# A change to a kernel

A Trainium2 kernel in Tile for eight cores. Each change is traced through the code before it is run; then its result is given, and at the end why.

## The reference

~~~python
import jax, jax.numpy as jnp
from jax import lax
import numpy as np
D_MODEL = 1024
BATCH = 1
SEQ = 2048
DEPTH = 1
HEAD_DIM = 64
N_Q_HEADS = 8
N_KV_HEADS = 2
GROUP = N_Q_HEADS // N_KV_HEADS
ATTN_WIDTH = N_Q_HEADS * HEAD_DIM
KV_WIDTH = N_KV_HEADS * HEAD_DIM
WINDOW = 128
BLOCK = 128
ROT_DIM = HEAD_DIM // 4
ROPE_THETA = 500000.0
CONV_WIDTH = D_MODEL - ATTN_WIDTH
CONV_K = 3
MIX_WIDTH = ATTN_WIDTH + CONV_WIDTH
IN_SPLITS = [ATTN_WIDTH, KV_WIDTH, KV_WIDTH, ATTN_WIDTH,
             CONV_WIDTH, CONV_WIDTH, CONV_WIDTH, CONV_WIDTH]
IN_WIDTH = sum(IN_SPLITS)
EPS = 1e-5
kernel_name = "hybrid_swa_sink_shortconv_block"
def rms_norm(x, g):
    xf = x.astype(jnp.float32)
    y = xf * lax.rsqrt(jnp.mean(xf * xf, axis=-1, keepdims=True) + EPS)
    return (y * g.astype(jnp.float32)).astype(x.dtype)
def partial_rope(t, pos):
    half = ROT_DIM // 2
    inv_freq = ROPE_THETA ** (-jnp.arange(0, ROT_DIM, 2, dtype=jnp.float32) / ROT_DIM)
    ang = pos.astype(jnp.float32)[:, None] * inv_freq[None, :]
    cos = jnp.cos(ang)[None, :, None, :]
    sin = jnp.sin(ang)[None, :, None, :]
    rot = t[..., :ROT_DIM].astype(jnp.float32)
    x1, x2 = rot[..., :half], rot[..., half:]
    r = jnp.concatenate([x1 * cos - x2 * sin, x2 * cos + x1 * sin], axis=-1)
    return jnp.concatenate([r.astype(t.dtype), t[..., ROT_DIM:]], axis=-1)
def sliding_window_sink_attention(q, k, v, sinks):
    B, S, _, D = q.shape
    nb = S // BLOCK
    qb = q.reshape(B, nb, BLOCK, N_KV_HEADS, GROUP, D)
    kb = k.reshape(B, nb, BLOCK, N_KV_HEADS, D)
    vb = v.reshape(B, nb, BLOCK, N_KV_HEADS, D)
    pad = ((0, 0), (1, 0), (0, 0), (0, 0), (0, 0))
    kk = jnp.concatenate([jnp.pad(kb, pad)[:, :-1], kb], axis=2)
    vv = jnp.concatenate([jnp.pad(vb, pad)[:, :-1], vb], axis=2)
    scale = 1.0 / np.sqrt(D)
    s = jnp.einsum('bnqkgd,bnskd->bnkgqs', qb, kk,
                   preferred_element_type=jnp.float32) * scale
    qi = jnp.arange(BLOCK)[:, None]
    kj = jnp.arange(2 * BLOCK)[None, :]
    delta = qi + BLOCK - kj
    band = (delta >= 0) & (delta < WINDOW)
    valid = (jnp.arange(nb)[:, None] * BLOCK + kj - BLOCK) >= 0
    mask = (band[None] & valid[:, None, :])[None, :, None, None]
    s = jnp.where(mask, s, -jnp.inf)
    sink = sinks.astype(jnp.float32).reshape(N_KV_HEADS, GROUP)[None, None, :, :, None, None]
    m = jnp.maximum(jnp.max(s, axis=-1, keepdims=True), sink)
    p = jnp.exp(s - m)
    denom = jnp.sum(p, axis=-1, keepdims=True) + jnp.exp(sink - m)
    prob = (p / denom).astype(v.dtype)
    o = jnp.einsum('bnkgqs,bnskd->bnqkgd', prob, vv,
                   preferred_element_type=jnp.float32)
    return o.reshape(B, S, N_Q_HEADS * D).astype(q.dtype)
def causal_short_conv(u, w):
    S = u.shape[1]
    up = jnp.pad(u, ((0, 0), (CONV_K - 1, 0), (0, 0)))
    y = w[0] * up[:, 0:S]
    for j in range(1, CONV_K):
        y = y + w[j] * up[:, j:j + S]
    return y
def setup_float32(seed: int = 0) -> dict:
    key = jax.random.key(0)
    ks = jax.random.split(key, 8)
    f32 = jnp.float32
    x = jax.random.normal(ks[0], (BATCH, SEQ, D_MODEL), f32)
    norm_g = 1.0 + 0.02 * jax.random.normal(ks[1], (D_MODEL,), f32)
    w_in = jax.random.normal(ks[2], (D_MODEL, IN_WIDTH), f32) * D_MODEL ** -0.5
    sinks = 0.5 * jax.random.normal(ks[3], (N_Q_HEADS,), f32)
    conv_w = jax.random.normal(ks[4], (CONV_K, CONV_WIDTH), f32) * CONV_K ** -0.5
    w_out = jax.random.normal(ks[5], (MIX_WIDTH, D_MODEL), f32) * MIX_WIDTH ** -0.5
    final_g = 1.0 + 0.02 * jax.random.normal(ks[6], (D_MODEL,), f32)
    return {"x": x, "norm_g": norm_g, "w_in": w_in, "sinks": sinks,
            "conv_w": conv_w, "w_out": w_out, "final_g": final_g}
def reference_float32(x, norm_g, w_in, sinks, conv_w, w_out, final_g):
    B, S, _ = x.shape
    pos = jnp.arange(S, dtype=jnp.int32)
    h = x
    for _ in range(DEPTH):
        xn = rms_norm(h, norm_g)
        proj = jnp.einsum('bsd,de->bse', xn, w_in)
        offs = list(np.cumsum(IN_SPLITS)[:-1])
        q, k, v, g_attn, b_gate, c_gate, h_in, g_conv = jnp.split(proj, offs, axis=-1)
        q = partial_rope(q.reshape(B, S, N_Q_HEADS, HEAD_DIM), pos)
        k = partial_rope(k.reshape(B, S, N_KV_HEADS, HEAD_DIM), pos)
        v = v.reshape(B, S, N_KV_HEADS, HEAD_DIM)
        attn = sliding_window_sink_attention(q, k, v, sinks)
        y_attn = attn * jax.nn.silu(g_attn)
        y_conv = b_gate * causal_short_conv(c_gate * h_in, conv_w)
        y_conv = y_conv * jax.nn.silu(g_conv)
        mix = jnp.concatenate([y_attn, y_conv], axis=-1)
        h = h + jnp.einsum('bse,ed->bsd', mix, w_out)
    return rms_norm(h, final_g)
_drawn_inputs = setup_float32
def setup_float32(seed=0):
    import zlib
    import numpy as np
    out = dict(_drawn_inputs(seed))
    spreads = {}
    factors = {'norm_g': 3.397, 'sinks': 64.0, 'final_g': 7.503}
    for name, (base, spread) in spreads.items():
        noise = np.random.default_rng([zlib.crc32(name.encode()), seed]).standard_normal(out[name].shape)
        drawn = base * np.exp(spread * noise) if base else spread * noise
        out[name] = __import__('jax').numpy.asarray(drawn.astype(out[name].dtype))
    for name, factor in factors.items():
        out[name] = (out[name] * factor).astype(out[name].dtype)
    return out
def setup_inputs():
    return {k: jnp.asarray(v).astype(jnp.bfloat16) for k, v in setup_float32(0).items()}
def reference(**inputs):
    out = reference_float32(**{k: v.astype(jnp.float32) for k, v in inputs.items()})
    return jax.tree.map(lambda v: v.astype(jnp.bfloat16), out)
~~~

## The kernel

This version passes the check below.

~~~python
import numpy as np
import ml_dtypes
from contextlib import ExitStack
from concourse import bass, mybir
from concourse.libnrt import PhysicalAddress, logical_to_physical_core_id
from concourse.replica_groups import get_dma_mask_from_physical
BF = mybir.dt.bfloat16
F32 = mybir.dt.float32
ALU = mybir.AluOpType
ACT = mybir.ActivationFunctionType
ET = mybir.EngineType
SEQ, D, NCORE = 2048, 1024, 8
TOK = SEQ // NCORE
KC = D // 128
QC, KCOL, VC, GA, BG, CG, HI, GC = 0, 512, 640, 768, 1280, 1792, 2304, 2816
EPS = 1e-5
NEG = -1e30
def input_shard_spec():
    return {"x": (None, ("core_a", "core_b", "hbm"), None)}
def _tables():
    freq = 500000.0 ** (-np.arange(0, 16, 2, dtype=np.float32) / 16.0)
    rope = np.zeros((NCORE, 128, 2, TOK), np.float32)
    flag = np.ones((NCORE, 128, 1), np.float32)
    flag[0] = 0.0
    for c in range(NCORE):
        pos = (c * TOK + np.arange(TOK)).astype(np.float32)
        ang = pos[None, :] * freq[:, None].astype(np.float32)
        rope[c, :, 0, :] = 1.0
        for h in range(2):
            rope[c, h * 64 : h * 64 + 8, 0] = np.cos(ang)
            rope[c, h * 64 + 8 : h * 64 + 16, 0] = np.cos(ang)
            rope[c, h * 64 : h * 64 + 8, 1] = -np.sin(ang)
            rope[c, h * 64 + 8 : h * 64 + 16, 1] = np.sin(ang)
    quads = (np.arange(128)[:, None] % 32 == np.arange(128)[None, :] % 32).astype(np.float32)
    return rope, flag, quads
def _phys(rank_base, rank):
    return logical_to_physical_core_id(rank_base + rank)
def _route(arm, dst_rank, engines=16):
    base = arm.logical - arm.logical % 8
    dst = _phys(base, dst_rank)
    mask = get_dma_mask_from_physical(int(arm) % 128, dst)
    bits = [b for b in range(16) if mask >> b & 1][:engines]
    pa = PhysicalAddress.from_phys(dst, node_id=arm.node_id_4)
    return dict(pid=pa.pnc, routing_id=pa.rid, dma_engine_mask=sum(1 << b for b in bits))
def _sent_by(arm, src_rank):
    base = arm.logical - arm.logical % 8
    full = bin(get_dma_mask_from_physical(_phys(base, src_rank), int(arm) % 128)).count("1")
    return min(full, 8) if src_rank in FAR else full
NEAR, FAR = (0, 1, 2, 3), (4, 5, 6, 7)
def kernel(tc, ins, outs):
    nc = tc.nc
    x, w_in, w_out = ins["x"], ins["w_in"], ins["w_out"]
    norm_g, sinks, conv_w, final_g = ins["norm_g"], ins["sinks"], ins["conv_w"], ins["final_g"]
    xr = x.rearrange("o s d -> (o s) d")
    outr = outs[0].rearrange("o s d -> (o s) d")
    bf = ml_dtypes.bfloat16
    rope_np, flag_np, quad_np = _tables()
    rope_d = nc.inline_tensor(rope_np.astype(bf), name="ropetab")
    flag_d = nc.inline_tensor(flag_np, name="flagtab")
    quad_d = nc.inline_tensor(quad_np, name="quadtab")
    with ExitStack() as st:
        cst = st.enter_context(tc.tile_pool(name="cst", bufs=1))
        wk = st.enter_context(tc.tile_pool(name="wk", bufs=2))
        ps = st.enter_context(tc.tile_pool(name="ps", bufs=8, space=bass.MemoryType.PSUM))
        def bank(dt=F32):
            return ps.tile([128, 512 if dt == F32 else 1024], dt, name="bank", tag="bank")
        recv = [cst.tile([128, NCORE, D], BF, name=f"recv{t}") for t in range(2)]
        HB = cst.tile([128, 3, 128], BF, name="HB")
        UH = cst.tile([128, 4, 2], BF, name="UH")
        cc = st.enter_context(
            tc.collective(
                replica_groups=[list(range(8))],
                shared_outs=[recv[1][:], recv[0][:], HB[:], UH[:]],
                sems=14,
            )
        )
        S_KV, S_U = cc.sems[0], cc.sems[1]
        S_NEAR, S_FAR = cc.sems[2:8], cc.sems[8:14]
        ident = cst.tile([128, 128], BF, name="ident")
        nc.gpsimd.memset(ident[:], 1.0)
        nc.gpsimd.affine_select(
            out=ident[:], in_=ident[:], compare_op=ALU.is_equal, fill=0.0, base=0, pattern=[[-1, 128]],
            channel_multiplier=1,
        )
        pid = nc.gpsimd.partition_id()
        xs = [cst.tile([128, D], BF, name=f"x{t}") for t in range(2)]
        small = cst.tile([8, 128], BF, name="small")
        smallw = cst.tile([128, 128], BF, name="smallw")
        nc.vector.memset(smallw[:], 0.0)
        nc.scalar.dma_start(out=small[:], in_=norm_g.rearrange("(k p) -> k p", p=128))
        nc.sync.dma_start(out=xs[1][:], in_=xr[128:256, :])
        nc.sync.dma_start(out=xs[0][:], in_=xr[0:128, :])
        win = cst.tile([128, KC, 3328], BF, name="win")
        wv = w_in.rearrange("(k p) c -> p k c", p=128)
        flight = []
        def paced(i, depth):
            if len(flight) >= depth:
                tc.add_manual_dep(
                    i.ins, flight[-depth].ins.name,
                    mybir.DependencyInfo(mybir.DependencyClass.Sync, mybir.DependencyReason.DATA),
                    reason="pace",
                )
            flight.append(i)
        def after(i, j):
            tc.add_manual_dep(
                i.ins, j.ins.name,
                mybir.DependencyInfo(mybir.DependencyClass.NoSync, mybir.DependencyReason.DATA),
                reason="order",
            )
            return i
        def load_w(c0, n, depth=3):
            paced(nc.sync.dma_start(out=win[:, :, c0 : c0 + n], in_=wv[:, :, c0 : c0 + n]), depth)
        nc.sync.dma_start(out=win[:, 0:4, KCOL : KCOL + 256], in_=wv[:, 0:4, KCOL : KCOL + 256])
        paced(nc.sync.dma_start(out=win[:, 4:8, KCOL : KCOL + 256], in_=wv[:, 4:8, KCOL : KCOL + 256]), 3)
        rope = cst.tile([128, 2, TOK], BF, name="rope")
        nc.gpsimd.dma_start(out=rope[:], in_=rope_d[bass.ds(pid, 1)].rearrange("c p a f -> (c p) a f"))
        flag = cst.tile([128, 1], F32, name="flag")
        nc.gpsimd.dma_start(out=flag[:], in_=flag_d[bass.ds(pid, 1), :, :].rearrange("c p f -> (c p) f"))
        nc.sync.dma_start(out=win[:, 0:4, QC : QC + 256], in_=wv[:, 0:4, QC : QC + 256])
        paced(nc.sync.dma_start(out=win[:, 4:8, QC : QC + 256], in_=wv[:, 4:8, QC : QC + 256]), 3)
        load_w(QC + 256, 256)
        nc.sync.dma_start(out=smallw[0:12, :], in_=conv_w.rearrange("j (t p) -> (j t) p", p=128))
        load_w(GA, 256)
        snk = cst.tile([128, 8], BF, name="snk")
        nc.sync.dma_start(out=snk[:], in_=sinks.rearrange("(o h) -> o h", o=1).partition_broadcast(128))
        load_w(GA + 256, 256)
        for half in range(2):
            for base in (CG, HI):
                load_w(base + 256 * half, 256)
        for half in range(2):
            for base in (GC, BG):
                load_w(base + 256 * half, 256)
        gfin2 = cst.tile([128, 512], BF, name="gfin2")
        gfin4 = cst.tile([128, 256], BF, name="gfin4")
        quadm = cst.tile([128, 128], F32, name="quadm")
        wout = cst.tile([128, KC, D], BF, name="wout")
        nc.sync.dma_start(out=quadm[:], in_=quad_d[:, :])
        for hf in (2, 3, 0, 1):
            paced(nc.sync.dma_start(
                out=wout[:, 2 * hf : 2 * hf + 2, :],
                in_=w_out[256 * hf : 256 * hf + 256, :].rearrange("(t p) c -> p t c", p=128),
            ), 4)
        xres = [cst.tile([128, 512], BF, name=f"xres{i}") for i in range(2)]
        for i in range(2):
            for c in range(2):
                nc.sync.dma_start(
                    out=xres[i][c * 64 : c * 64 + 64, :],
                    in_=xr[128 + 64 * i : 192 + 64 * i, c * 512 : c * 512 + 512],
                )
        gf = final_g.rearrange("(o h) -> o h", o=1)
        for n, g in ((2, gfin2), (4, gfin4)):
            w, p = D // n, 128 // n
            for c in range(n):
                nc.sync.dma_start(out=g[c * p : c * p + p, :], in_=gf[:, c * w : c * w + w].partition_broadcast(p))
        warm = cst.tile([128, 512], BF, name="warm")
        nc.vector.memset(warm[:], 0.0)
        mhalf = cst.tile([128, 1], F32, name="mhalf")
        nc.gpsimd.memset(mhalf[:], -0.5)
        epsc = cst.tile([128, 1], F32, name="epsc")
        nc.gpsimd.memset(epsc[:], EPS)
        ones = cst.tile([128, 128], BF, name="ones")
        nc.vector.memset(ones[:], 1.0)
        tiny = cst.tile([128, 1], F32, name="tiny")
        mixT = cst.tile([128, KC, TOK], BF, name="mixT")
        xgT = cst.tile([128, 2, KC, 128], BF, name="xgT")
        xnT = cst.tile([128, KC, TOK], BF, name="xnT")
        KV = cst.tile([128, 2, 3, 128], BF, name="KV")
        qT = cst.tile([128, 4, TOK], BF, name="qT")
        sg = cst.tile([128, 4, TOK], BF, name="sg")
        U = cst.tile([128, 4, 2 + TOK], BF, name="U")
        Y = cst.tile([128, 4, TOK], BF, name="Y")
        us = cst.tile([128, 4, 2], BF, name="us")
        pcol = cst.tile([128, 8], F32, name="pcol")
        wtap = cst.tile([128, 2, 12], BF, name="wtap")
        nsnk = cst.tile([128, 8], F32, name="nsnk")
        psnk = cst.tile([128, 8], F32, name="psnk")
        msq = cst.tile([128, 2], F32, name="msq")
        rin = cst.tile([128, 2], F32, name="rin")
        nrin = cst.tile([128, 2], F32, name="nrin")
        hrin = cst.tile([128, 2], F32, name="hrin")
        rb = cst.tile([128, TOK], F32, name="rb")
        st.enter_context(tc.manual_schedule(engines={ET.PE, ET.DVE, ET.Activation}))
        def dummy(n):
            for _ in range(n):
                wb = bank()
                nc.tensor.matmul(wb[:], lhsT=warm[:, 0:128], rhs=warm[:], start=True, stop=True)
        nc.scalar.activation(tiny[:], ones[:, 0:1], ACT.Exp)
        dummy(5)
        tp0 = bank(BF)
        nc.tensor.transpose(tp0[:, 0:8], small[:], ident[0:8, 0:8])
        nc.vector.tensor_copy(pcol[:, 0:8], tp0[:, 0:8])
        SPLIT = {1: 4, 0: 5}
        tps = {}
        for t in (1, 0):
            for a, b in ((0, SPLIT[t]), (SPLIT[t], KC)):
                tp = tps[t, a] = bank(BF)
                for k in range(a, b):
                    nc.tensor.transpose(
                        tp[:, (k - a) * 128 : (k - a + 1) * 128], xs[t][:, k * 128 : (k + 1) * 128], ident[:]
                    )
        for t in (1, 0):
            junk = wk.tile([128, D], BF, name="junk", tag="junk", bufs=2)
            nc.scalar.activation(junk[:], xs[t][:], ACT.Square, scale=1.0 / 32, accum_out=msq[:, t : t + 1])
            nc.gpsimd.tensor_tensor(msq[:, t : t + 1], msq[:, t : t + 1], epsc[:], ALU.add)
            nc.gpsimd.tensor_tensor(rin[:, t : t + 1], msq[:, t : t + 1], mhalf[:], ALU.pow)
        for t, a, b in ((1, 0, 4), (1, 4, 8), (0, 0, 5)):
            nc.vector.tensor_tensor(
                xgT[:, t, a:b],
                tps[t, a][:, 0 : (b - a) * 128].rearrange("p (k c) -> p k c", k=b - a),
                pcol[:].unsqueeze(2)[:, a:b].to_broadcast([128, b - a, 128]),
                ALU.mult,
            )
        for k in range(5, KC):
            nc.scalar.activation(
                xgT[:, 0, k], tps[0, 5][:, (k - 5) * 128 : (k - 4) * 128], ACT.Copy, scale=pcol[:, k : k + 1]
            )
        def proj(o, c0, t0, t1):
            for k in range(KC):
                nc.tensor.matmul(
                    o, lhsT=win[:, k, c0 : c0 + 128], rhs=xnT[:, k, t0:t1], start=(k == 0), stop=(k == KC - 1)
                )
        def proj_raw(o, c0, t, k0, k1):
            for k in range(k0, k1):
                nc.tensor.matmul(
                    o, lhsT=win[:, k, c0 : c0 + 128], rhs=xgT[:, t, k], start=(k == 0), stop=(k == KC - 1)
                )
        shuf = [(i ^ 8) if i < 16 else i for i in range(32)]
        def rotate(raw, nj, t0, t1):
            n = nj * (t1 - t0)
            sh = wk.tile([128, 512], BF, name="sh", tag="sh", bufs=2)
            nc.vector.stream_shuffle(sh[:, 0:n], raw[:, 0:n], shuf)
            v = lambda a: a[:, 0:n].rearrange("p (j t) -> p j t", j=nj)
            tb = lambda i: rope[:, i : i + 1, t0:t1].to_broadcast([128, nj, t1 - t0])
            nc.vector.tensor_tensor(v(sh), v(sh), tb(1), ALU.mult)
            nc.vector.tensor_tensor(v(raw), v(raw), tb(0), ALU.mult)
            return sh
        def raw_tile():
            return wk.tile([128, 512], BF, name="raw", tag="raw", bufs=2)
        nc.gpsimd.tensor_scalar(hrin[:], rin[:], 0.5, None, ALU.mult)
        kp, vp, rp = bank(), bank(), bank()
        dg = cst.tile([128, 2, 2, 128], BF, name="dg")
        for t in (1, 0):
            nc.vector.tensor_scalar(dg[:, 0, t], ident[:], rin[:, t : t + 1], None, ALU.mult)
            nc.vector.scalar_tensor_tensor(
                dg[:, 1, t], ident[:], rin[:, t : t + 1], dg[:, 0, t], ALU.mult, ALU.subtract
            )
        for t in (1, 0):
            for k0, k1 in ((0, 4), (4, KC)) if t else ((0, KC),):
                o = slice(t * 128, (t + 1) * 128)
                for k in range(k0, k1):
                    nc.tensor.matmul(
                        kp[:, o], lhsT=win[:, k, KCOL : KCOL + 128], rhs=xgT[:, t, k], start=(k == 0), stop=(k == KC - 1)
                    )
                for k in range(k0, k1):
                    nc.tensor.matmul(
                        vp[:, o], lhsT=xgT[:, t, k], rhs=win[:, k, VC : VC + 128], start=(k == 0), stop=(k == KC - 1)
                    )
        def scale_sum(t):
            o = rp[:, t * 128 : t * 128 + 128]
            for i in range(2):
                nc.tensor.matmul(o, lhsT=ones[:], rhs=dg[:, i, t], start=(i == 0), stop=(i == 1))
            if t == 0:
                nc.scalar.copy(rb[:], rp[:, 0:TOK])
                for u in (1, 0):
                    nc.scalar.activation(
                        KV[:, u, 2, :], vp[:, u * 128 : (u + 1) * 128], ACT.Copy, scale=hrin[:, u : u + 1]
                    )
        def scale_x(eng, a, b):
            return eng.tensor_tensor(
                xnT[:, a:b, :].rearrange("p k (t c) -> p k t c", t=2),
                xgT[:, :, a:b].rearrange("p t k c -> p k t c"),
                rb[:].rearrange("p (t c) -> p t c", t=2).unsqueeze(1).to_broadcast([128, b - a, 2, 128]),
                ALU.mult,
            )
        qp = {1: bank(), 0: bank()}
        scale_sum(1)
        for j in range(4):
            for k0, k1 in ((0, 4), (4, KC)) if j == 0 else ((0, KC),):
                for t in (1, 0):
                    proj_raw(qp[t][:, j * 128 : (j + 1) * 128], QC + j * 128, t, k0, k1)
                if k1 == 4:
                    scale_sum(0)
        qraw = {}
        for t in (1, 0):
            qraw[t] = raw_tile()
            nc.scalar.activation(qraw[t][:], qp[t][:], ACT.Copy, scale=0.125)
        def query_rope(t):
            sh = rotate(qraw[t], 4, t * 128, t * 128 + 128)
            v = lambda a: a[:].rearrange("p (j t) -> p j t", j=4)
            nc.vector.tensor_tensor(qT[:, :, t * 128 : t * 128 + 128], v(qraw[t]), v(sh), ALU.add)
        raw = wk.tile([128, TOK], BF, name="kraw")
        nc.vector.tensor_tensor(raw[:], kp[:, 0:TOK], rb[:], ALU.mult)
        xn = scale_x(nc.gpsimd, 4, 8)
        scale_x(nc.vector, 0, 4)
        sh = rotate(raw, 1, 0, TOK)
        for z in range(2):
            p = slice(z * 64, z * 64 + 64)
            nc.vector.tensor_tensor(
                KV[p, :, z, :],
                raw[p, 0:TOK].rearrange("p (t c) -> p t c", t=2),
                sh[p, 0:TOK].rearrange("p (t c) -> p t c", t=2),
                ALU.add,
            )
        for z in range(2):
            p, o = slice(z * 64, z * 64 + 64), slice(64 - z * 64, 128 - z * 64)
            nc.vector.tensor_copy(KV[o, :, z, :], KV[p, :, z, :])
        for arm in tc.SwitchCoreId([ET.Pool]):
            cc.remote_dma(HB[:], KV[:, 1], remote_sem=S_KV, **_route(arm, (arm.logical + 1) % 8, 8))
        cc.wait_inc(S_KV, 8, acquire=[HB[:]])
        nc.gpsimd.tensor_scalar(nrin[:], rin[:], -1.0, None, ALU.mult)
        msame = cst.tile([128, 128], BF, name="msame")
        msameT = cst.tile([128, 128], BF, name="msameT")
        for m, sign in ((msame, 1), (msameT, -1)):
            nc.gpsimd.memset(m[:], 1.0)
            nc.gpsimd.affine_select(
                out=m[:], in_=m[:], compare_op=ALU.is_ge, fill=0.0, base=0, pattern=[[-sign, 128]],
                channel_multiplier=sign,
            )
        VP = cst.tile([128, 128], BF, name="VP")
        VD = cst.tile([128, 2, 128], BF, name="VD")
        after(nc.gpsimd.tensor_tensor(VD[:, 1], KV[:, 1, 2], KV[:, 0, 2], ALU.subtract), xn)
        nc.gpsimd.tensor_scalar(VP[:], HB[:, 2], flag[:], None, ALU.mult)
        nc.gpsimd.tensor_tensor(VD[:, 0], KV[:, 0, 2], VP[:], ALU.subtract)
        fneg = cst.tile([128, 1], F32, name="fneg")
        after(nc.gpsimd.tensor_scalar(fneg[:], flag[:], -NEG, NEG, ALU.mult, ALU.add), xn)
        query_rope(1)
        tpw = bank(BF)
        nc.tensor.transpose(tpw[:, 0:128], smallw[:], ident[:])
        nc.vector.tensor_scalar(wtap[:, 1], tpw[:, 0:12], 0.5, None, ALU.mult)
        nc.vector.tensor_copy(wtap[:, 0], tpw[:, 0:12])
        nc.vector.tensor_scalar(nsnk[:], snk[:], -1.0, None, ALU.mult)
        nc.vector.tensor_copy(psnk[:], snk[:])
        query_rope(0)
        gp = {1: bank(), 0: bank()}
        def gate_mm(j):
            for t in (1, 0):
                for jj in (j, j + 1):
                    proj(gp[t][:, jj * 128 : (jj + 1) * 128], GA + jj * 128, t * 128, t * 128 + 128)
        gth = {}
        def gate_tanh(t):
            gth[t] = wk.tile([128, 512], BF, name="th", tag="th", bufs=2)
            nc.scalar.activation(gth[t][:], gp[t][:], ACT.Tanh, scale=0.5)
        def gate_attn(t):
            v = lambda a: a[:].rearrange("p (j t) -> p j t", j=4)
            nc.vector.scalar_tensor_tensor(
                sg[:, :, t * 128 : t * 128 + 128], v(gth[t]), 1.0, v(gp[t]), ALU.add, ALU.mult
            )
        class Att:
            pass
        att = []
        for t in range(2):
            a = Att()
            a.sb = {}
            a.PT = {}
            a.rmax = cst.tile([128, 8], F32, name=f"rmax{t}")
            a.nm = cst.tile([128, 8], F32, name=f"nm{t}")
            a.es = cst.tile([128, 8], F32, name=f"es{t}")
            a.den = cst.tile([128, 8], F32, name=f"den{t}")
            a.rden = cst.tile([128, 8], F32, name=f"rden{t}")
            a.sm = cst.tile([128, 8, 128], F32, name=f"sm{t}")
            a.P = cst.tile([128, 8, 128], BF, name=f"P{t}")
            a.PT = cst.tile([128, 2, 2, 4, 128], BF, name=f"PT{t}")
            att.append(a)
        def scores_mm(t, g):
            sb = att[t].sb[g] = [bank() for z in range(2)]
            for i in range(2):
                for z in range(2):
                    p = slice(z * 64, z * 64 + 64)
                    q = qT[p, 2 * g + i, t * 128 : (t + 1) * 128]
                    o = sb[z][:, i * 256 : i * 256 + 256]
                    if t == 1:
                        nc.tensor.matmul(
                            o.rearrange("p (b s) -> p b s", b=2), lhsT=q, rhs=KV[p, :, g, :], start=True, stop=True
                        )
                    else:
                        nc.tensor.matmul(o[:, 0:128], lhsT=q, rhs=HB[p, g, :], start=True, stop=True)
                        nc.tensor.matmul(o[:, 128:256], lhsT=q, rhs=KV[p, 0, g, :], start=True, stop=True)
        def heads(t, g, z):
            return att[t].sm[:, 4 * g : 4 * g + 4].rearrange("p (i z) k -> p z i k", z=2)[:, z]
        def scores_copy(t, g):
            for z in range(2):
                sb = att[t].sb[g][z][:].rearrange("p (i k) -> p i k", i=2)[:, :, 0:128]
                if t == 1:
                    nc.scalar.copy(heads(t, g, z), sb)
                else:
                    nc.scalar.activation(heads(t, g, z), sb, ACT.Identity, bias=fneg[:])
        def scores_max(t, g):
            a = att[t]
            for z in range(2):
                nc.vector.copy_predicated(
                    heads(t, g, z),
                    msame[:].bitcast(mybir.dt.uint16).unsqueeze(1).to_broadcast([128, 2, 128]),
                    a.sb[g][z][:].rearrange("p (i k) -> p i k", i=2)[:, :, 128:256],
                )
            nc.vector.tensor_reduce(
                a.rmax[:, 4 * g : 4 * g + 4], a.sm[:, 4 * g : 4 * g + 4], mybir.AxisListType.X, ALU.max
            )
            hs = slice(4 * g, 4 * g + 4)
            nc.vector.scalar_tensor_tensor(
                a.nm[:, hs], a.rmax[:, hs], nrin[:, t : t + 1], nsnk[:, hs], ALU.mult, ALU.min
            )
            nc.vector.tensor_tensor(a.es[:, hs], a.nm[:, hs], psnk[:, hs], ALU.add)
        def scores_exp(t, g, js=range(4)):
            a = att[t]
            for j in js:
                h = 4 * g + j
                nc.scalar.activation(
                    a.P[:, h, :], a.sm[:, h, :], ACT.Exp, bias=a.nm[:, h : h + 1], scale=rin[:, t : t + 1],
                    accum_out=a.den[:, h : h + 1],
                )
            if g == 1 and js[-1] == 3:
                nc.scalar.activation(a.es[:], a.es[:], ACT.Exp)
        def denom(t):
            a = att[t]
            nc.vector.tensor_tensor(a.den[:], a.den[:], a.es[:], ALU.add)
        def rdenom(t):
            a = att[t]
            nc.vector.reciprocal(a.rden[:], a.den[:])
            for g in range(2):
                p, hs = a.P[:, 4 * g : 4 * g + 4], slice(4 * g, 4 * g + 4)
                nc.gpsimd.tensor_tensor(p, p, a.rden[:, hs].unsqueeze(2).to_broadcast([128, 4, 128]), ALU.mult)
        def probs_T(t, g, eng):
            a = att[t]
            tp = bank(F32 if t == 0 else BF)
            for j in range(4):
                o = slice(j * 128, j * 128 + 128)
                if t == 1:
                    nc.tensor.transpose(tp[:, o], a.P[:, g * 4 + j], ident[:])
                else:
                    for z in range(0, 128, 64):
                        nc.tensor.matmul(
                            tp[z : z + 64, o], lhsT=a.P[:, g * 4 + j, z : z + 64], rhs=ident[:], start=True, stop=True
                        )
            def evac():
                nc.scalar.copy(a.PT[:, 0, g], tp[:, 0:512].rearrange("p (j q) -> p j q", j=4))
            def split():
                return eng.tensor_tensor(
                    a.PT[:, 1, g], a.PT[:, 0, g], msameT[:].unsqueeze(1).to_broadcast([128, 4, 128]), ALU.mult
                )
            return evac, split
        def attend(t):
            a = att[t]
            op = bank()
            for g in range(2):
                for b in range(2):
                    for z in range(2):
                        v = (VD[:, t] if b else VP if t == 0 else KV[:, 0, 2])[:, g * 64 : g * 64 + 64]
                        nc.tensor.matmul(
                            op[z * 64 : z * 64 + 64, g * 256 : g * 256 + 256],
                            lhsT=v,
                            rhs=a.PT[:, b, g].rearrange("p (i z) q -> p z i q", z=2)[:, z],
                            start=(b == 0),
                            stop=(b == 1),
                        )
            nc.vector.tensor_tensor(
                mixT[:, 0:4, t * 128 : (t + 1) * 128], op[:].rearrange("p (j q) -> p j q", j=4),
                sg[:, :, t * 128 : (t + 1) * 128], ALU.mult,
            )
        SPAN = [(0, 126), (126, 256)]
        def conv_in(e, t, n=1):
            t0, t1 = SPAN[t]
            w = t1 - t0
            cp = bank()
            for a, base in ((0, CG), (1, HI)):
                for i in range(n):
                    o = (a * n + i) * w
                    proj(cp[:, o : o + w], base + (e + i) * 128, t0, t1)
            v = cp[:, 0 : 2 * n * w].rearrange("p (a i c) -> p a i c", a=2, i=n)
            cs = wk.tile([128, n, w], BF, name="cs", tag=f"cs{t}", bufs=4 // n)
            nc.scalar.copy(cs[:], v[:, 0])
            def mul():
                nc.vector.tensor_tensor(U[:, e : e + n, 2 + t0 : 2 + t1], v[:, 1], cs[:], ALU.mult)
            return mul
        Y1 = cst.tile([128, 4, 128], BF, name="Y1")
        Y2 = cst.tile([128, 4, 128], BF, name="Y2")
        def tap(t, j, n):
            return wtap[:, t, 4 * j : 4 * j + 4].unsqueeze(2).to_broadcast([128, 4, n])
        def conv_taps01(t):
            a, b = (128, 256) if t else (2, 128)
            nc.gpsimd.tensor_tensor(Y[:, :, a:b], U[:, :, a:b], tap(t, 0, b - a), ALU.mult)
            return nc.gpsimd.tensor_tensor(Y1[:, :, 0 : b - a], U[:, :, a + 1 : b + 1], tap(t, 1, b - a), ALU.mult)
        def conv_tap2_mul(t, eng):
            a, b = (128, 256) if t else (2, 128)
            return eng.tensor_tensor(Y2[:, :, 0 : b - a], U[:, :, a + 2 : b + 2], tap(t, 2, b - a), ALU.mult)
        def conv_tap2_add(t):
            a, b = (128, 256) if t else (2, 128)
            nc.vector.tensor_tensor(Y[:, :, a:b], Y[:, :, a:b], Y1[:, :, 0 : b - a], ALU.add)
            nc.vector.tensor_tensor(Y[:, :, a:b], Y[:, :, a:b], Y2[:, :, 0 : b - a], ALU.add)
        def conv_edge():
            after(nc.gpsimd.tensor_scalar(U[:, :, 0:2], UH[:], flag[:], None, ALU.mult), owned)
            acc = wk.tile([128, 4, 2], F32, name="acc")
            tmp = wk.tile([128, 4, 2], F32, name="tmp")
            w = lambda j: tap(0, j, 2)
            nc.gpsimd.tensor_tensor(acc[:], U[:, :, 0:2], w(0), ALU.mult)
            nc.gpsimd.tensor_tensor(tmp[:], U[:, :, 1:3], w(1), ALU.mult)
            nc.gpsimd.tensor_tensor(acc[:], acc[:], tmp[:], ALU.add)
            nc.gpsimd.tensor_tensor(tmp[:], U[:, :, 2:4], w(2), ALU.mult)
            nc.gpsimd.tensor_tensor(Y[:, :, 0:2], acc[:], tmp[:], ALU.add)
        def conv_gate(es, t0, t1, mid=None):
            n, m = t1 - t0, len(es)
            gc, gb = bank(), bank()
            view = lambda a: a[:, 0 : m * n].rearrange("p (i c) -> p i c", i=m)
            for i, e in enumerate(es):
                proj(gc[:, i * n : i * n + n], GC + e * 128, t0, t1)
                if mid:
                    mid()
            sc = wk.tile([128, m, n], BF, name="sc", tag="sc", bufs=2)
            th = wk.tile([128, m, n], BF, name="thc", tag="thc", bufs=2)
            nc.scalar.activation(th[:], view(gc), ACT.Tanh, scale=0.5)
            def silu():
                nc.vector.scalar_tensor_tensor(sc[:], th[:], 1.0, view(gc), ALU.add, ALU.mult)
            def taps():
                nc.vector.tensor_tensor(sc[:], sc[:], Y[:, es[0] : es[-1] + 1, t0:t1], ALU.mult)
            def last():
                for i, e in enumerate(es):
                    proj(gb[:, i * n : i * n + n], BG + e * 128, t0, t1)
                nc.vector.tensor_tensor(mixT[:, 4 + es[0] : 5 + es[-1], t0:t1], view(gb), sc[:], ALU.mult)
            return silu, taps, last
        sc0 = cst.tile([128, 4, 128], BF, name="sc0")
        def late_silu(mid):
            gc = bank()
            for e in range(4):
                for k in range(KC):
                    if e == 2 and k == 2:
                        r = mid()
                    nc.tensor.matmul(
                        gc[:, e * 128 : e * 128 + 128], lhsT=win[:, k, GC + e * 128 : GC + e * 128 + 128],
                        rhs=xnT[:, k, 0:128], start=(k == 0), stop=(k == KC - 1),
                    )
            nc.scalar.activation(sc0[:], gc[:].rearrange("p (i c) -> p i c", i=4), ACT.Silu)
            return r
        def late_b(t0, t1):
            gb, n = bank(), t1 - t0
            for e in range(4):
                proj(gb[:, e * n : e * n + n], BG + e * 128, t0, t1)
            view = gb[:, 0 : 4 * n].rearrange("p (i c) -> p i c", i=4)
            for a in range(0, n, 32):
                nc.vector.tensor_tensor(
                    mixT[:, 4:8, t0 + a : t0 + a + 32], view[:, :, a : a + 32], sc0[:, :, t0 + a : t0 + a + 32], ALU.mult
                )
        PIECES = [(128, 64, 2), (192, 64, 2), (0, 32, 4), (32, 32, 4), (64, 32, 4), (96, 32, 4)]
        def landing(i, ranks):
            t0, n, _ = PIECES[i]
            return recv[t0 // 128][t0 % 128 : t0 % 128 + n, ranks, :]
        def rows(i):
            t0, n, _ = PIECES[i]
            return outr.rearrange("(r p) d -> p r d", p=TOK)[t0 : t0 + n]
        def exchange(*sends):
            for arm in tc.SwitchCoreId([ET.Pool]):
                rank = arm.logical % 8
                for i, y in sends if rank else ():
                    n, w = PIECES[i][1:]
                    sem = S_NEAR[i] if rank in NEAR else S_FAR[i]
                    r = _route(arm, 0, 16 if rank in NEAR else 8)
                    pieces = []
                    for c in range(w):
                        cols = slice(c * D // w, (c + 1) * D // w)
                        dst = bass.Dst(
                            landing(i, rank)[:, cols], rid=r["routing_id"], pnc=r["pid"], write_sem=sem.sem
                        )
                        pieces.append(([y[c * n : c * n + n, :]], [dst]))
                    cc.remote_dma_fused(
                        [bass.RemoteDMATransfer(dma_engine_mask=r["dma_engine_mask"], pieces=pieces)]
                    )
        def store(i):
            for arm in tc.SwitchCoreId([ET.Pool, ET.SP]):
                if arm.logical % 8 == 0:
                    for ranks, sem in ((NEAR, S_NEAR[i]), (FAR, S_FAR[i])):
                        sl = slice(ranks[0], ranks[-1] + 1)
                        cc.wait_entry_barrier(synchronizes=[])
                        cc.wait_inc(sem, sum(_sent_by(arm, r) for r in ranks if r), acquire=[landing(i, sl)])
                        nc.sync.dma_start(out=rows(i)[:, sl, :], in_=landing(i, sl))
        def output_mm(i, ob, k0, k1, order=None):
            t0, n, w = PIECES[i]
            f = D // w
            first, last = (order[0], order[-1]) if order else (0 if i < 2 else -1, KC - 1)
            order = order or range(k0, k1)
            for k in order:
                for c in range(w):
                    cols = slice(c * f, c * f + f)
                    if k < 0:
                        l, rh = ident[:, t0 % 128 : t0 % 128 + n], xs[t0 // 128][:, cols]
                    else:
                        l, rh = mixT[:, k, t0 : t0 + n], wout[:, k, cols]
                    nc.tensor.matmul(
                        ob[c * n : c * n + n, 0:f], lhsT=l, rhs=rh, start=(k == first), stop=(k == last)
                    )
        def output_sq(i, ob):
            f = D // PIECES[i][2]
            if i < 2:
                h = wk.tile([128, 512], F32, name="h", tag="h", bufs=2)
                nc.vector.tensor_tensor(h[:], ob[:], xres[i][:], ALU.add)
                ob = h
            jk = wk.tile([128, 512], BF, name="junk3", tag="junk", bufs=2)
            s = wk.tile([128, 1], F32, name="s")
            nc.scalar.activation(jk[:, 0:f], ob[:, 0:f], ACT.Square, scale=1.0 / 32, accum_out=s[:])
            return ob, s
        def output_z(i, ob):
            f = D // PIECES[i][2]
            z = wk.tile([128, 512], BF, name="z", tag="z", bufs=2)
            nc.vector.tensor_tensor(z[:, 0:f], ob[:, 0:f], (gfin2 if f == 512 else gfin4)[:], ALU.mult)
            return z
        def output_rms(i, ob, s):
            sw, ms = wk.tile([128, 1], F32, name="sw"), wk.tile([128, 1], F32, name="ms")
            for c in (0, 64):
                nc.vector.tensor_copy(sw[c : c + 64], s[64 - c : 128 - c])
            nc.vector.scalar_tensor_tensor(ms[:], s[:], EPS, sw[:], ALU.add, ALU.add)
            r = wk.tile([128, 1], F32, name="rout")
            nc.gpsimd.tensor_tensor(r[:], ms[:], mhalf[:], ALU.pow)
            return r
        def output_std(i, ob, s):
            pb = bank()
            for c in range(0, 128, 32):
                nc.tensor.matmul(pb[c : c + 32, 0:1], lhsT=quadm[:, c : c + 32], rhs=s[:], start=True, stop=True)
            r = wk.tile([128, 1], F32, name="std")
            nc.scalar.activation(r[:], pb[:, 0:1], ACT.Sqrt, bias=epsc[:])
            z = output_z(i, ob)
            nc.vector.reciprocal(r[:], r[:])
            return z, r
        def output_y(i, z, r):
            w = PIECES[i][2]
            y = cst.tile([128, D // w], BF, name=f"y{i}")
            nc.vector.tensor_scalar(y[:], z[:, 0 : D // w], r[:], None, ALU.mult)
            return y
        def own_rows(i, y, copy, groups=None):
            n, w = PIECES[i][1:]
            f = D // w
            for c in groups or range(w):
                r = copy(landing(i, 0)[:, c * f : c * f + f], y[c * n : c * n + n, :])
            return r
        gate_mm(0)
        scores_mm(1, 0)
        scores_mm(1, 1)
        scores_copy(1, 0)
        scores_copy(1, 1)
        gate_mm(2)
        scores_max(1, 0)
        gate_tanh(1)
        scores_exp(1, 0)
        gate_tanh(0)
        u0, u1 = conv_in(0, 1), conv_in(1, 1)
        gate_attn(1)
        scores_max(1, 1)
        gate_attn(0)
        scores_exp(1, 1)
        u0()
        u1()
        v01 = conv_in(0, 0, 2)
        scores_mm(0, 0)
        scores_mm(0, 1)
        denom(1)
        rdenom(1)
        v01()
        scores_copy(0, 0)
        scores_copy(0, 1)
        scores_max(0, 0)
        u2, u3 = conv_in(2, 1), conv_in(3, 1)
        u2()
        u3()
        nc.vector.tensor_copy(us[:], U[:, :, TOK : TOK + 2])
        tapped = conv_taps01(1)
        for arm in tc.SwitchCoreId([ET.Pool]):
            cc.remote_dma(UH[:], us[:], remote_sem=S_U, **_route(arm, (arm.logical + 1) % 8, 8))
        cc.wait_inc(S_U, 8, acquire=[UH[:]])
        scores_max(0, 1)
        pt = []
        def probs1():
            pt.append(probs_T(1, len(pt), nc.gpsimd))
            if len(pt) == 1:
                pt[0][0]()
                scores_exp(0, 0, (0, 1))
        g01 = conv_gate((0, 1), 128, 256, probs1)
        pt[1][0]()
        for _, split in pt:
            after(split(), tapped)
        scores_exp(0, 0, (2, 3))
        conv_tap2_mul(1, nc.vector)
        g01[0]()
        conv_tap2_add(1)
        g01[1]()
        g01[2]()
        scores_exp(0, 1, (0, 1))
        g23 = conv_gate((2, 3), 128, 256)
        scores_exp(0, 1, (2, 3))
        g23[0]()
        denom(0)
        g23[1]()
        rdenom(0)
        g23[2]()
        v23 = conv_in(2, 0, 2)
        nc.scalar.activation(tiny[:], ones[:, 0:1], ACT.Silu)
        attend(1)
        v23()
        conv_taps01(0)
        b0 = bank()
        output_mm(0, b0, 0, KC, (4, 5, 6, 7, 0, 1, 2, 3))
        pt = probs_T(0, 0, nc.vector), probs_T(0, 1, nc.vector)
        pt[0][0]()
        o0 = output_sq(0, b0)
        pt[1][0]()
        z0 = output_z(0, o0[0])
        b1 = bank()
        output_mm(1, b1, 0, 4)
        r0 = output_rms(0, *o0)
        pt[0][1]()
        pt[1][1]()
        y0 = output_y(0, z0, r0)
        exchange((0, y0))
        owned = own_rows(0, y0, nc.gpsimd.tensor_copy, (0,))
        own_rows(0, y0, nc.scalar.copy, (1,))
        conv_edge()
        output_mm(1, b1, 4, KC)
        o1 = output_sq(1, b1)
        attend(0)
        store(0)
        r1 = late_silu(lambda: (output_z(1, o1[0]), output_rms(1, *o1)))
        conv_tap2_mul(0, nc.vector)
        nc.scalar.activation(tiny[:], ones[:, 0:1], ACT.Sqrt)
        y1 = output_y(1, *r1)
        conv_tap2_add(0)
        exchange((1, y1))
        own_rows(1, y1, nc.gpsimd.tensor_copy)
        nc.vector.tensor_tensor(sc0[:], sc0[:], Y[:, :, 0:128], ALU.mult)
        store(1)
        late_b(0, 96)
        b2, b3, b4, b5 = bank(), bank(), bank(), bank()
        output_mm(2, b2, -1, KC)
        o2 = output_sq(2, b2)
        output_mm(3, b3, -1, 4)
        r2 = output_std(2, *o2)
        y2 = output_y(2, *r2)
        output_mm(3, b3, 4, KC)
        o3 = output_sq(3, b3)
        own_rows(2, y2, nc.scalar.copy, (0,))
        own_rows(2, y2, nc.vector.tensor_copy, (1, 2, 3))
        output_mm(4, b4, -1, 5)
        r3 = output_std(3, *o3)
        y3 = output_y(3, *r3)
        output_mm(4, b4, 5, KC)
        o4 = output_sq(4, b4)
        own_rows(3, y3, nc.scalar.copy, (0,))
        own_rows(3, y3, nc.vector.tensor_copy, (1, 2, 3))
        late_b(96, 128)
        output_mm(5, b5, -1, 1)
        r4 = output_std(4, *o4)
        y4 = output_y(4, *r4)
        output_mm(5, b5, 1, KC)
        o5 = output_sq(5, b5)
        own_rows(4, y4, nc.vector.tensor_copy, (1, 2, 3))
        r5 = output_std(5, *o5)
        own_rows(4, y4, nc.scalar.copy, (0,))
        y5 = output_y(5, *r5)
        own_rows(5, y5, nc.scalar.copy, (0, 1))
        own_rows(5, y5, nc.vector.tensor_copy, (2, 3))
        exchange((2, y2), (3, y3), (4, y4), (5, y5))
        for i in (2, 3, 4, 5):
            store(i)
~~~

## The check

Each version is built for the chip and then run in the instruction-level simulator with its race detector on. The run must end, and the outputs must be finite and agree with the reference within bounds. A version can fail by a data race, a semaphore race, a deadlock, NaN or inf, wrong values, a read of memory that it has not written, or a refusal by the build. The simulator fills memory that was never written with NaN and refuses most reads of bytes that still belong to an earlier tile. Tile gives a tile its slot at its first write; tiles of one tag take their slots in the order in which the code first writes them, while other ready work may be reordered; a deadlock over slots is found when the kernel is built. The race detector takes semaphore waits and drains, with what follows from them, as order. Queue order serves between TensorE's matmuls and transposes, except in the row-tile case below; on another engine it does not order a compute instruction's write after an earlier compute instruction's read, whatever the distance. It also counts as data races, when nothing orders them, two engines on one PSUM bank and 32-partition quadrant, reads included; two matmuls from different row tiles of one tiling mode into one bank and quadrant; and two Pool instructions in which different Q7 cores both read or both write the same 16 partitions, the cores being counted from each operand's start partition. A wait on an engine's compute instruction covers its earlier compute instructions. Most reads of SBUF or PSUM bytes last written under another tensor's name are refused, padding included.

## Change 1, to the kernel above

~~~diff
--- before.py
+++ after.py
@@ -475,19 +475,16 @@
         Y2 = cst.tile([128, 4, 128], BF, name="Y2")
         def tap(t, j, n):
             return wtap[:, t, 4 * j : 4 * j + 4].unsqueeze(2).to_broadcast([128, 4, n])
-        def conv_taps01(t):
+        def conv_tap(t, j, eng, e0=0, e1=4):
             a, b = (128, 256) if t else (2, 128)
-            nc.gpsimd.tensor_tensor(Y[:, :, a:b], U[:, :, a:b], tap(t, 0, b - a), ALU.mult)
-            return nc.gpsimd.tensor_tensor(Y1[:, :, 0 : b - a], U[:, :, a + 1 : b + 1], tap(t, 1, b - a), ALU.mult)
-        def conv_tap2_mul(t, eng):
+            out = (Y[:, e0:e1, a:b], Y1[:, e0:e1, 0 : b - a], Y2[:, e0:e1, 0 : b - a])[j]
+            w = wtap[:, t, 4 * j + e0 : 4 * j + e1].unsqueeze(2).to_broadcast([128, e1 - e0, b - a])
+            return eng.tensor_tensor(out, U[:, e0:e1, a + j : b + j], w, ALU.mult)
+        def conv_add(t, tap):
             a, b = (128, 256) if t else (2, 128)
-            return eng.tensor_tensor(Y2[:, :, 0 : b - a], U[:, :, a + 2 : b + 2], tap(t, 2, b - a), ALU.mult)
-        def conv_tap2_add(t):
-            a, b = (128, 256) if t else (2, 128)
-            nc.vector.tensor_tensor(Y[:, :, a:b], Y[:, :, a:b], Y1[:, :, 0 : b - a], ALU.add)
-            nc.vector.tensor_tensor(Y[:, :, a:b], Y[:, :, a:b], Y2[:, :, 0 : b - a], ALU.add)
-        def conv_edge():
-            after(nc.gpsimd.tensor_scalar(U[:, :, 0:2], UH[:], flag[:], None, ALU.mult), owned)
+            nc.vector.tensor_tensor(Y[:, :, a:b], Y[:, :, a:b], tap[:, :, 0 : b - a], ALU.add)
+        def conv_edge(prev):
+            after(nc.gpsimd.tensor_scalar(U[:, :, 0:2], UH[:], flag[:], None, ALU.mult), prev)
             acc = wk.tile([128, 4, 2], F32, name="acc")
             tmp = wk.tile([128, 4, 2], F32, name="tmp")
             w = lambda j: tap(0, j, 2)
@@ -517,18 +514,11 @@
                 nc.vector.tensor_tensor(mixT[:, 4 + es[0] : 5 + es[-1], t0:t1], view(gb), sc[:], ALU.mult)
             return silu, taps, last
         sc0 = cst.tile([128, 4, 128], BF, name="sc0")
-        def late_silu(mid):
+        def late_silu():
             gc = bank()
             for e in range(4):
-                for k in range(KC):
-                    if e == 2 and k == 2:
-                        r = mid()
-                    nc.tensor.matmul(
-                        gc[:, e * 128 : e * 128 + 128], lhsT=win[:, k, GC + e * 128 : GC + e * 128 + 128],
-                        rhs=xnT[:, k, 0:128], start=(k == 0), stop=(k == KC - 1),
-                    )
+                proj(gc[:, e * 128 : e * 128 + 128], GC + e * 128, 0, 128)
             nc.scalar.activation(sc0[:], gc[:].rearrange("p (i c) -> p i c", i=4), ACT.Silu)
-            return r
         def late_b(t0, t1):
             gb, n = bank(), t1 - t0
             for e in range(4):
@@ -658,7 +648,8 @@
         u2()
         u3()
         nc.vector.tensor_copy(us[:], U[:, :, TOK : TOK + 2])
-        tapped = conv_taps01(1)
+        conv_tap(1, 0, nc.gpsimd)
+        tapped = conv_tap(1, 1, nc.gpsimd)
         for arm in tc.SwitchCoreId([ET.Pool]):
             cc.remote_dma(UH[:], us[:], remote_sem=S_U, **_route(arm, (arm.logical + 1) % 8, 8))
         cc.wait_inc(S_U, 8, acquire=[UH[:]])
@@ -672,11 +663,14 @@
         g01 = conv_gate((0, 1), 128, 256, probs1)
         pt[1][0]()
         for _, split in pt:
-            after(split(), tapped)
+            tapped = after(split(), tapped)
+        for j in range(2):
+            after(conv_tap(0, j, nc.gpsimd, 0, 2), tapped)
         scores_exp(0, 0, (2, 3))
-        conv_tap2_mul(1, nc.vector)
+        conv_tap(1, 2, nc.vector)
         g01[0]()
-        conv_tap2_add(1)
+        conv_add(1, Y1)
+        conv_add(1, Y2)
         g01[1]()
         g01[2]()
         scores_exp(0, 1, (0, 1))
@@ -691,7 +685,9 @@
         nc.scalar.activation(tiny[:], ones[:, 0:1], ACT.Silu)
         attend(1)
         v23()
-        conv_taps01(0)
+        conv_tap(0, 2, nc.vector)
+        conv_tap(0, 1, nc.vector, 2, 4)
+        conv_edge(conv_tap(0, 0, nc.gpsimd, 2, 4))
         b0 = bank()
         output_mm(0, b0, 0, KC, (4, 5, 6, 7, 0, 1, 2, 3))
         pt = probs_T(0, 0, nc.vector), probs_T(0, 1, nc.vector)
@@ -706,18 +702,19 @@
         pt[1][1]()
         y0 = output_y(0, z0, r0)
         exchange((0, y0))
-        owned = own_rows(0, y0, nc.gpsimd.tensor_copy, (0,))
+        own_rows(0, y0, nc.gpsimd.tensor_copy, (0,))
         own_rows(0, y0, nc.scalar.copy, (1,))
-        conv_edge()
         output_mm(1, b1, 4, KC)
         o1 = output_sq(1, b1)
         attend(0)
         store(0)
-        r1 = late_silu(lambda: (output_z(1, o1[0]), output_rms(1, *o1)))
-        conv_tap2_mul(0, nc.vector)
+        r1 = output_rms(1, *o1)
+        conv_add(0, Y1)
+        z1 = output_z(1, o1[0])
+        late_silu()
         nc.scalar.activation(tiny[:], ones[:, 0:1], ACT.Sqrt)
-        y1 = output_y(1, *r1)
-        conv_tap2_add(0)
+        y1 = output_y(1, z1, r1)
+        conv_add(0, Y2)
         exchange((1, y1))
         own_rows(1, y1, nc.gpsimd.tensor_copy)
         nc.vector.tensor_tensor(sc0[:], sc0[:], Y[:, :, 0:128], ALU.mult)
~~~

### Trace

1. Hunks in order.
 - `conv_taps01`, `conv_tap2_mul` and `conv_tap2_add` become `conv_tap(t, j, eng, e0, e1)` and `conv_add(t, tap)`. They touch Y, Y1, Y2, U and wtap.
 - `conv_edge` takes `prev` in place of `owned`. It touches UH and U[:, :, 0:2].
 - `late_silu` loses `mid` and calls `proj` into one bank.
 - The t=1 taps 0 and 1 are now two `conv_tap` calls on Pool.
 - After the probability splits, two Pool taps for t=0, e 0..1 are added. They write Y and Y1.
 - `conv_tap2_add(1)` becomes two `conv_add` calls.
 - After `v23()`, tap 2 for t=0 goes to DVE, tap 1 for e 2..3 to DVE and tap 0 for e 2..3 to Pool, followed by `conv_edge`.
 - Around y1 the order is now rms, `conv_add(0, Y1)`, z, `late_silu`, y1, `conv_add(0, Y2)`.

2. Index arithmetic of `conv_tap`. For t=1, a, b = 128, 256, and the reads are U[128+j : 256+j], width 128. For t=0, a, b = 2, 128, width 126, and the reads are U[2+j : 128+j]. The output `(Y[..., a:b], Y1[..., 0:b-a], Y2[..., 0:b-a])[j]` has the same width. The weight slice `4*j + e0 : 4*j + e1` with e0=0, e1=2, j=1 is columns 4..5, and with e0=2, e1=4, j=1 it is 6..7; the layout was (j t), four per tap. Operand shapes are [128, 2, 126] or [128, 4, 128], all SBUF, so Pool may take them. The parameter `tap` of `conv_add` shadows the function only inside that body; `conv_edge` still sees the function.

3. Are the U columns of the early t=0 taps written? Tap 0 for e 0..1 reads U[:, 0:2, 2:128], and tap 1 reads U[:, 0:2, 3:129]. `v01` writes e 0..1, columns 2..127 (SPAN 0..126). `u0` and `u1` write columns 128..257. All three calls precede the new loop, so the read is after its writers.

4. Does the early tap 0 disturb Y? It writes Y[:, 0:2, 2:128], while the t=1 half lives in Y[:, :, 128:256]. These are disjoint columns, and `g01` reads only `Y[..., 128:256]`.

5. Does the early tap 1 disturb Y1? There is a single tile: `Y1 = cst.tile([128, 4, 128], BF, name="Y1")`, with no t dimension, and both halves write from column 0. In code order:
 - `tapped = conv_tap(1, 1, nc.gpsimd)` writes Y1[:, 0:4, 0:128] with w1·U[:, :, 129:257].
 - The new loop at j=1, `after(conv_tap(0, j, nc.gpsimd, 0, 2), tapped)`, writes Y1[:, 0:2, 0:126] with w1·U[:, 0:2, 3:129].
 - Then `conv_add(1, Y1)` reads `tap[:, :, 0 : b - a]`, that is Y1[:, :, 0:128], into Y[:, :, 128:256].
 The t=1 products for e 0..1 in columns 0..125 are replaced before their only reader. Columns 126..127, and e 2..3, keep the right values.

6. Could the dependency tracking rescue the reader? Dependencies follow the order in which the code issues the accesses. The t=0 write is issued before the add, so the write is after the t=1 write, and the add waits for the t=0 write. No reader of the t=1 product stands between the two writes: between them come the UH send, `scores_max(0, 1)`, the gate matmuls, the splits and the j=0 tap into Y. Every schedule therefore gives the add the t=0 data. It is ordered, so no race is raised on Y1. The bytes are written under the same name, so no stale-read refusal arises either.

7. Size of the error. For e = 0, 1 (256 of 512 conv channels) and local tokens 128..253 on every core, the middle tap uses u from 126 tokens earlier: Y column 128+c gets U[3+c] in place of U[129+c]. It also uses wtap[:, 0], which is unhalved, where t=1 needs wtap[:, 1] with its 0.5 (the tanh form gives 2·silu). conv_w has a spread near 0.58 and u is a product of two unit-size projections, so the wrong term is as large as the right one or larger. `g01[1]` multiplies it into `sc`, `g01[2]` into mixT[:, 4:6, 128:256], and `output_mm(0, ...)` and `output_mm(1, ...)` sum those into pieces 0 and 1. The result is a sizeable fraction of h, then scaled by final_g near 7.5. It is finite.

8. The t=0 use of Y1 later. `conv_tap(0, 1, nc.vector, 2, 4)` writes e 2..3 after `conv_add(1, Y1)`, and e 0..1 remain from the early write, so `conv_add(0, Y1)` at [:, :, 0:126] is right. Y2 is rewritten by `conv_tap(0, 2, nc.vector)` only after `conv_add(1, Y2)` has read it.

9. Moved `conv_edge`: UH is acquired by `cc.wait_inc(S_U, 8, acquire=[UH[:]])`, still earlier in the code. U[:, :, 2:4], read by the edge taps, comes from `v01` and `v23`, both before. `prev` is a Pool tap that needs only `v23`, a DVE product. Each core's UH send precedes its wait and reads only `us`, which does not depend on UH, so no ring of waits forms.

10. Could the new waits close a cycle? DVE at `conv_add(1, Y1)` waits for the Pool taps. Those stand behind the splits, which need the ScalarE copies `pt[0][0]` and `pt[1][0]`. These depend on PE transposes of t=1 probabilities and on Pool's earlier normalisation. The DVE work behind them (`denom`, `rdenom` for t=1) is issued earlier, so the chain ends.

11. `late_silu` and the tail. `proj` issues the same 32 matmuls into one bank with the same start and stop. `output_rms(1)` and `output_z(1)` read s and h of `output_sq(1)`, issued before. z uses the second of two slots. `conv_add(0, Y2)` still precedes the multiplication of sc0 by Y[:, :, 0:128], and Y[:, :, 0:2] comes from `conv_edge`. No new bank or tag appears.

12. Weighing: builder, ordering and slots show no fault in the printed lines. The Y1 overwrite in step 5 is certain on every schedule, is properly ordered, and yields finite data of the wrong half. The forecast is that the run ends and the comparison rejects rows 128..253 of each core's block.

Verdict before the run: it gives wrong values (chance of passing: 3 in 100).

### Result

The version gave wrong values.

~~~text
AssertionError: relative error 5.779976e-01 > 2e-2
assert 0.5779975660074085 < 0.02
~~~

## Trying a fix

Step 5 found this fault. The relative error 0.578 against the bound 2e-2 is the finite, wrong middle tap that reaches `conv_add(1, Y1)`. The repair must let both halves' products live at once, so each t gets its own `Y1` tile and the early Pool taps stay.

~~~diff
--- before.py
+++ after.py
@@ -472,5 +472,5 @@
                 nc.vector.tensor_tensor(U[:, e : e + n, 2 + t0 : 2 + t1], v[:, 1], cs[:], ALU.mult)
             return mul
-        Y1 = cst.tile([128, 4, 128], BF, name="Y1")
+        Y1 = [cst.tile([128, 4, 128], BF, name=f"Y1{t}") for t in range(2)]
         Y2 = cst.tile([128, 4, 128], BF, name="Y2")
         def tap(t, j, n):
@@ -478,5 +478,5 @@
         def conv_tap(t, j, eng, e0=0, e1=4):
             a, b = (128, 256) if t else (2, 128)
-            out = (Y[:, e0:e1, a:b], Y1[:, e0:e1, 0 : b - a], Y2[:, e0:e1, 0 : b - a])[j]
+            out = (Y[:, e0:e1, a:b], Y1[t][:, e0:e1, 0 : b - a], Y2[:, e0:e1, 0 : b - a])[j]
             w = wtap[:, t, 4 * j + e0 : 4 * j + e1].unsqueeze(2).to_broadcast([128, e1 - e0, b - a])
             return eng.tensor_tensor(out, U[:, e0:e1, a + j : b + j], w, ALU.mult)
@@ -670,5 +670,5 @@
         conv_tap(1, 2, nc.vector)
         g01[0]()
-        conv_add(1, Y1)
+        conv_add(1, Y1[1])
         conv_add(1, Y2)
         g01[1]()
@@ -710,5 +710,5 @@
         store(0)
         r1 = output_rms(1, *o1)
-        conv_add(0, Y1)
+        conv_add(0, Y1[0])
         z1 = output_z(1, o1[0])
         late_silu()
~~~

The early t=0 products go to `Y1[0]`, so `conv_add(1, Y1[1])` reads the t=1 products whole. `Y1[0]` is filled by Pool for e 0..1 and by DVE for e 2..3 before its add. `Y2` needs no copy, since its t=0 write follows its t=1 reader. The extra tile takes 1 KiB per partition, and the printed tiles seem to leave room. A fault hidden in the moved `conv_edge` is the remaining, small risk. Chance of passing: 93 in 100.

The patched version passed the check.

The run confirms that the printed check accepts `Y1[t]` with the early Pool taps, the moved `conv_edge` and the reordered tail kept; the patched version was not run on a chip. The patch cures the fault and gives up 1 KiB per partition. Moving the t=0 tap 1 behind `conv_add(1, Y1)` would also mend it, at the price of the earlier position. No run tested the moved lines alone.

## Why change 1 failed

The deciding rule, that a value must be read before its buffer is reused, comes from the code's own order of accesses, which Tile keeps; nothing in it rests on the simulator. In the passing kernel `conv_taps01(0)` came after `conv_tap2_add(1)`, so one scratch tile could serve both halves in turn.

The trace in hindsight. Step 5 decided it, with step 6 rightly showing that every schedule gives the add the t=0 data.

Step 7 has one false figure: "u is a product of two unit-size projections". The inputs scale `norm_g` by 3.397, so the normalised x and each projection have a spread near 3.4, and u is near 11.5. The conclusion that the wrong term is as large as the right one or larger stands. Step 2's list of operand shapes is also incomplete: `conv_tap(0, 2, nc.vector)` works on [128, 4, 126]. That tap runs on VectorE over operands of equal width, so nothing turned on the omission.

The patched version passed with the rest of the change in place, so the doubts closed in steps 9 to 11 show no fault in the simulator. How much of the error came from the wrong tokens and how much from the unhalved weight was not run.

To carry over. When a step of one half is moved ahead of the other half's last read, check each scratch tile it writes for a half index, and list the tile's writes and reads in code order: a properly ordered overwrite raises no race and shows only as wrong values.
